# A change to a kernel

A Trainium2 kernel in Tile. Each change is traced through the code before it is run; then its result is given, and at the end why.

## The inputs

From the reference program:

~~~python
D_MODEL = 1024
BATCH = 1
SEQ = 2048
DEPTH = 1
DEC_BATCH = 8
DEC_SEQ = 8
PAST_LEN = 4096
PAGE_SIZE = 128
HEAD_DIM = 64
ATT_HEADS = (D_MODEL // 2) // HEAD_DIM
ATT_KV_HEADS = ATT_HEADS // 4
ATT_GROUP = ATT_HEADS // ATT_KV_HEADS
WINDOW = 128
ATT_BLOCK = WINDOW
ROPE_THETA = 10000.0
GLA_HEADS = 4
GLA_DK = (D_MODEL // 4) // GLA_HEADS
GLA_DV = (D_MODEL // 2) // GLA_HEADS
GLA_RANK = 16
GLA_GATE_TEMP = 16.0
GLA_CHUNK = 16
D_FF = 4 * D_MODEL
ATT_WIDTH = ATT_HEADS * HEAD_DIM
KV_WIDTH = ATT_KV_HEADS * HEAD_DIM
GLA_KW = GLA_HEADS * GLA_DK
GLA_VW = GLA_HEADS * GLA_DV
MIX_WIDTH = ATT_WIDTH + GLA_VW
IN_WIDTH = ATT_WIDTH + 2 * KV_WIDTH + 2 * GLA_KW + 2 * GLA_VW + GLA_RANK
EPS = 1e-6
kernel_name = "hymba_swa_sink_gla_sandwich_step"
_drawn_inputs = setup_inputs
def setup_inputs(seed: int = 0) -> dict:
    key = jax.random.key(seed)
    ks = jax.random.split(key, 20)
    nrm = jax.random.normal
    f32 = jnp.float32
    return {
        "x_prompt": nrm(ks[0], (BATCH, SEQ, D_MODEL), f32),
        "x_sample": nrm(ks[1], (DEC_BATCH, DEC_SEQ, D_MODEL), f32),
        "cache_k": nrm(ks[2], (DEPTH, DEC_BATCH, WINDOW, ATT_KV_HEADS, HEAD_DIM), f32),
        "cache_v": nrm(ks[3], (DEPTH, DEC_BATCH, WINDOW, ATT_KV_HEADS, HEAD_DIM), f32),
        "state_gla": nrm(ks[4], (DEPTH, DEC_BATCH, GLA_HEADS, GLA_DK, GLA_DV), f32),
        "w_in": nrm(ks[5], (DEPTH, D_MODEL, IN_WIDTH), f32) * D_MODEL ** -0.5,
        "w_gk2": nrm(ks[6], (DEPTH, GLA_RANK, GLA_KW), f32) * GLA_RANK ** -0.5,
        "b_gk": 0.02 * nrm(ks[7], (DEPTH, GLA_KW), f32),
        "g_gla": 1.0 + 0.05 * nrm(ks[8], (DEPTH, GLA_DV), f32),
        "sinks": 0.5 * nrm(ks[9], (DEPTH, ATT_HEADS), f32),
        "w_out": nrm(ks[10], (DEPTH, MIX_WIDTH, D_MODEL), f32) * MIX_WIDTH ** -0.5,
        "g_mix_pre": 1.0 + 0.05 * nrm(ks[11], (DEPTH, D_MODEL), f32),
        "g_mix_post": 1.0 + 0.05 * nrm(ks[12], (DEPTH, D_MODEL), f32),
        "g_ffn_pre": 1.0 + 0.05 * nrm(ks[13], (DEPTH, D_MODEL), f32),
        "g_ffn_post": 1.0 + 0.05 * nrm(ks[14], (DEPTH, D_MODEL), f32),
        "w_up": nrm(ks[15], (DEPTH, D_MODEL, D_FF), f32) * D_MODEL ** -0.5,
        "w_down": nrm(ks[16], (DEPTH, D_FF, D_MODEL), f32) * D_FF ** -0.5,
    }
def setup_inputs(seed=0):
    import zlib
    import numpy as np
    out = dict(_drawn_inputs(seed))
    spreads = {}
    factors = {'b_gk': 6.329, 'sinks': 8.0}
    for name, (base, spread) in spreads.items():
        noise = np.random.default_rng([zlib.crc32(name.encode()), seed]).standard_normal(out[name].shape)
        drawn = base * np.exp(spread * noise) if base else spread * noise
        out[name] = jnp.asarray(drawn.astype(out[name].dtype))
    for name, factor in factors.items():
        out[name] = (out[name] * factor).astype(out[name].dtype)
    return out
~~~

## The kernel

This version passes the check below. Parts that the changes do not touch are left out, as marked.

~~~python
from collections import deque
from contextlib import ExitStack
from itertools import chain, cycle, islice
import numpy as np
import concourse.bass as bass
import concourse.tile as tile
from concourse import mybir
from concourse.masks import make_identity
from concourse._compat import with_exitstack
F32 = mybir.dt.float32
F32R = mybir.dt.float32r
U8 = mybir.dt.uint8
# ... lines 13 to 17 left out
P = 128
D = 1024
KT = D // P
T = 2048
NB = T // P
# ... lines 23 to 25 left out
HD = 64
# ... lines 27 to 30 left out
NTILE = NB + 1
A_W = 768
A_N = 384
G_W = 1552
# ... lines 35 to 50 left out
G_EARLY, G_LATE = (3, 0), (1, 2)
# ... lines 52 to 58 left out
G_ORDER = (3, 0, 1, 2)
# ... lines 60 to 62 left out
B_ORDER = (*(j + b for j in range(4) for b in (0, 4)), NB, *(j + b for j in range(4) for b in (8, 12)))
def _level_tables(n, seg, levels):
    p = np.arange(n)
    k, t = p[:, None], p[None, :]
    same = (k // seg) == (t // seg)
    cols, masks = [], []
    for b in levels:
        start = t // (2 * b) * (2 * b)
        right = (t % (2 * b)) >= b
        cols.append(np.where(right, (k >= start + b) & (k <= t), (k > t) & (k < start + b)))
        mask = ((k // (2 * b)) == (t // (2 * b))) & ((k % (2 * b)) < b)
        masks.append(mask[:, right[0]])
    cols.append(same & (k <= t))
# ... lines 76 to 91 left out
    _, suf, msk = _level_tables(P, P, LEVELS)
# ... lines 93 to 112 left out
def f32(ap):
    return ap.bitcast(F32)
class InOrder:
    def __init__(self, tc, engine):
        self.tc, self.engine, self.last = tc, engine, None
    def __getattr__(self, name):
        call = getattr(self.engine, name)
        def queued(*a, **k):
            ins = call(*a, **k)
            if self.last is not None:
                how = mybir.DependencyInfo(mybir.DependencyClass.NoSync, mybir.DependencyReason.DATA)
                self.tc.add_manual_dep(ins.ins, self.last, how, reason="in order")
            self.last = ins.ins.name
            return ins
        return queued
@with_exitstack
def hybrid_step_kernel(ctx: ExitStack, tc: tile.TileContext, I, O):
# ... lines 130 to 138 left out
    nc.scalar.preload_act_table_set("natural_log_exp_and_others")
    def rows(i):
        return min(P, NTOK - i * P)
    def x_rows(i):
        return xp[i * P : (i + 1) * P, :] if i < NB else xs
    def y_rows(i):
        return yp[i * P : (i + 1) * P, :] if i < NB else ys
    te, ac, dv = (InOrder(tc, engine) for engine in (nc.tensor, nc.scalar, nc.vector))
    def open_pool(name, side="left"):
# ... lines 148 to 154 stand in the diff
    ps = ctx.enter_context(tc.tile_pool(name="ps", bufs=1, space=PSUM))
    cpool = ctx.enter_context(tc.tile_pool(name="cpool", bufs=1))
    dpool = ctx.enter_context(tc.tile_pool(name="dpool", bufs=1, space=DRAM))
    mix_d = [dpool.tile([P, KT, rows(i)], F32, name=f"mix_d{i}") for i in range(NTILE)]
    xt_d = [dpool.tile([P, 2, KT, rows(i)], F32, name=f"xt_d{i}") for i in range(NTILE)]
    h_d = [dpool.tile([P, 7, KT // 2, BT], F32, name=f"h_d{sb}") for sb in range(NSB)]
    s_d = [[dpool.tile([P, 7, BT], F32, name=f"s_d{sb}_{fc}") for fc in range(NFC)] for sb in range(NSB)]
    t_d = [dpool.tile([P, 4, 512], F32, name=f"t_d{fc}") for fc in range(NFC)]
    sm_d = dpool.tile([P, NFC, 2, 2 * NS], F32, name="sm_d")
    new_d = {name: dpool.tile([NS, P], F32, name=f"new_{name}") for name in "kv"}
    x1_d = [dpool.tile([rows(i), D], F32, name=f"x1_d{i}") for i in range(NTILE)]
# ... lines 166 to 179 left out
    def folded(out, p_, scalar=nc.scalar, vector=nc.vector):
        scalar.activation(out, p_[NS:], AF.Copy)
        vector.tensor_tensor(out, out, p_[:NS], op=ALU.add)
        return out
    def split_copy(hi, lo, src, vector=nc.vector):
        nc.scalar.activation(hi, src, AF.Copy)
        vector.tensor_tensor(lo, src, f32(hi), op=ALU.subtract)
    def split_gained(wh, wl, raw, k):
        g = gcol[:, k : k + 1]
        ac.activation(wh, raw, AF.Copy, scale=g)
        dv.scalar_tensor_tensor(wl, raw, g, f32(wh), op0=ALU.mult, op1=ALU.subtract)
    def load_raw(stg, k, c0, n, name, tag="w_raw", bufs=2):
        raw = stg.tile([P, n], F32, tag=tag, name=f"{name}_raw{k}", bufs=bufs)
        nc.sync.dma_start(raw, w_in[k * P : (k + 1) * P, c0 : c0 + n])
        return raw
    def three(ps, lh, ll, rh, rl, first, last, engine=nc.tensor):
        engine.matmul(ps, lh, rh, start=first, stop=False)
        engine.matmul(ps, lh, rl, start=False, stop=False)
        engine.matmul(ps, ll, rh, start=False, stop=last)
# ... lines 199 to 204 left out
    def open_gw(chunks):
        p_ = open_pool(f"g_w{chunks[0]}", "right")
        for c in chunks:
            gw[c] = (p_, *(p_.tile([P, KT, G_PAD[c]], F32R, tag=f"w{c}{u}", name=f"wg{c}_{u}") for u in range(2)))
        return p_
    def load_gw(c, k, *stage):
        return c, k, load_raw(sp, k, A_W + G_AT[c], g_width(c), f"wg{c}", *stage)
    def split_gw(c, k, raw):
        hi, lo = (t[:, k, : g_width(c)] for t in gw[c][1:])
        if c in G_LATE:
            split_gained(hi, lo, raw, k)
            return
        nc.gpsimd.tensor_tensor(raw, raw, gcol[:, k : k + 1].to_broadcast([P, g_width(c)]), op=ALU.mult)
        ac.activation(hi, raw, AF.Copy)
        nc.gpsimd.tensor_tensor(lo, raw, f32(hi), op=ALU.subtract)
# ... lines 220 to 234 left out
    def load_x(i):
        xs_in[i] = x = sp.tile([P, D], F32, tag="x", name=f"x_{i}", bufs=2)
# ... lines 237 to 241 left out
    def x_half(i, h, kind="d"):
# ... lines 243 to 245 left out
        kk = slice(h * 4, h * 4 + 4)
# ... lines 247 to 249 left out
        hi, lo = (t[:, kk, :n] for t in xTs[i])
        return (
            lambda: ac.activation(hi, pt[:, :, :n], AF.Copy),
            lambda: dv.tensor_tensor(lo, pt[:, :, :n], f32(hi), op=ALU.subtract),
        )
    def x_norm(i):
        n = rows(i)
        for u in range(2):
            stores.append((xt_d[i][:, u], f32(xTs[i][u][:, :, :n])))
        junk = sp.tile([P, D], mybir.dt.bfloat16, tag="kc", name=f"junk_{i}", bufs=1)
        ssq = sp.tile([P, 1], F32, tag="ssq", name=f"ssq_{i}", bufs=2)
        ac.activation(junk[:n], xs_in[i][:n], AF.Square, accum_out=ssq[:n])
        return lambda: rsqrt_mean(sp, rstd_all[:n, i : i + 1], ssq[:n], n, D, vector=dv)
# ... lines 263 to 266 left out
    def project(i, c, kind="a", wide=0):
        n = rows(i)
        xh, xl = xTs[i]
        p_ = bank([P, 512], kind, f"proj_{i}_{c}")
        proj[i, c] = p_
        cc = slice(c * A_N, (c + 1) * A_N)
        order = [(k, u) for u in range(3) for k in range(wide)] + [(k, u) for k in range(wide, KT) for u in range(3)]
        for k, u in order:
            x, w = ((xh, wh), (xh, wl), (xl, wh))[u]
            te.matmul(
                p_[:n, :A_N], x[:, k, :n], w[:, k, cc], start=k + u == 0, stop=k == KT - 1 and u == 2
# ... lines 278 to 281 left out
    def take_first(i):
        n = rows(i)
        qks[i] = sp.tile([P, 10, HD], F32, tag="qk", name=f"qk_{i}", bufs=2)
        scaled(qks[i].rearrange("p h d -> p (h d)")[:n, :A_N], i, proj.pop((i, 0))[:n, :A_N])
    def take_rest(i):
        n = rows(i)
        p_ = proj.pop((i, 1))
        w = 640 - A_N
        scaled(qks[i].rearrange("p h d -> p (h d)")[:n, A_N:640], i, p_[:n, :w])
        vps = p_[:n, w:A_N]
# ... lines 292 to 299 left out
        if i == NB - 1:
            vo = sp.tile([P, P], F32, tag="kc", name="vo", bufs=1)
            scaled(vo, i, p_[:n, w:A_N])
            stores.append((O["v_win_prompt"][0, 0].rearrange("w h d -> w (h d)"), vo))
        rs = rstd_all[:n, i : i + 1]
        return lambda: dv.scalar_tensor_tensor(vl, vps, rs, f32(vh), op0=ALU.mult, op1=ALU.subtract)
    def rotate(i, engine=nc.gpsimd):
        n = rows(i)
        qk, rope = qks.pop(i), ropes.pop(i)
# ... lines 309 to 328 left out
    half_of = slice(HD), slice(HD, P)
    def heads_T(i):
        n, rot = rows(i), rots.pop(i)
        if i == NB - 1:
            stores.append((O["k_win_prompt"][0, 0].rearrange("w h d -> w (h d)"), rot[:, 4].rearrange("p r d -> p (r d)")))
        if i == NB:
            for name, new in (("k", rot[:, 4].rearrange("p r d -> p (r d)")), ("v", vals[i])):
                stores.append((new_d[name], new[:NS]))
# ... lines 337 to 349 left out
        ks = sp.tile([P, 2, 2, P], F32R, tag="kh", name=f"kh_{i}", bufs=2)
        kl = sp.tile([P, 2, 2, P], F32R, tag="kl", name=f"kl_{i}", bufs=2)
        ac.activation(qs[0][half_of[0]], pq[half_of[0]], AF.Copy, scale=-0.125)
        for r in range(2):
            ac.activation(ks[half_of[r], r, 1, :], pk[half_of[r]], AF.Copy)
            if i > 0:
                nc.gpsimd.tensor_copy(ks[half_of[1 - r], r, 1, :], f32(ks[half_of[r], r, 1, :]))
            else:
                ac.activation(ks[half_of[1 - r], r, 1, :], pk[half_of[r]], AF.Copy)
        if i > 0:
            nc.gpsimd.tensor_copy(ks[:, :, 0, :], f32(heads[i - 1][1][:, :, 1, :]))
            nc.gpsimd.tensor_copy(kl[:, :, 0, :], f32(heads[i - 1][2][:, :, 1, :]))
        heads[i] = qs, ks, kl
        def lo(r):
            dv.tensor_tensor(kl[half_of[r], r, 1, :], pk[half_of[r]], f32(ks[half_of[r], r, 1, :]), op=ALU.subtract)
# ... lines 365 to 368 left out
        return {
            "lo0": lambda: lo(0),
            "hi1": lambda: ac.activation(qs[1][half_of[1]], pq[half_of[1]], AF.Copy, scale=-0.125),
            "lo1": lambda: lo(1),
        }
    def unit(i, r, jj, mo):
# ... lines 375 to 382 left out
        qs, ks, kl = heads[i]
        kh, kl = (t[:, r].rearrange("p a k -> p (a k)")[:, 2 * P - nk :] for t in (ks, kl))
# ... lines 385 to 421 left out
        both, hi, lo = ([v[:, r, u] for v in vs] for u in (slice(2), 0, 1))
        both = [v.rearrange("p u d -> p (u d)") for v in both]
        out = mo[rr, jj * 2 : jj * 2 + 2].rearrange("p j q -> p (j q)")
        if nkt == 1:
            te.matmul(av[:HD], hi[0], ph[:, 0], start=True, stop=False)
            te.matmul(av[:HD], hi[0], pl[:, 0], start=False, stop=False)
            te.matmul(av[:HD], lo[0], ph[:, 0], start=False, stop=True)
            yield
            ac.activation(out, av[:HD], AF.Copy)
        else:
            te.matmul(av, both[0], ph[:, 0], start=True, stop=False)
            for kt in range(2):
                te.matmul(av[:HD], hi[kt], pl[:, kt], start=False, stop=False)
# ... lines 435 to 440 left out
        if (r, jj) == (1, 1):
            stores.append((mix_d[i][:, 0:4, :], mo))
        yield
    def sample_unit(c, r, cached, kcs, mo):
        yield
        qs, kns = heads[NB]
        rr = slice(r * HD, (r + 1) * HD)
# ... lines 448 to 456 left out
        for b4 in range(4):
            b = c * 4 + b4
            lq = qs[rr, b].rearrange("p j t -> p (j t)")
            o_ = slice(b4 * 32, b4 * 32 + 32)
# ... lines 461 to 489 left out
        for b4 in range(4):
            o_ = slice(b4 * 32, b4 * 32 + 32)
# ... lines 492 to 497 left out
        if (c, r) == (1, 1):
            stores.append((mix_d[NB][:, 0:4, :], mo))
# ... lines 500 to 506 left out
    def projecting(i, xT, chunks, act=nc.scalar):
        n = rows(i)
        for c in chunks:
            p_ = bank([P, 512], "a", f"gproj_{i}_{c}")
            _, wh, wl = gw[c]
            products = ((xT[1], wh), (xT[1], wl)) if i == NB else ((xT[0], wh), (xT[0], wl), (xT[1], wh))
            for k in range(KT):
                for u, (x, w) in enumerate(products):
                    te.matmul(
                        p_[:, : g_width(c)], x[:, k, :], w[:, k, : g_width(c)],
# ... lines 517 to 522 left out
            src = folded(out, p_[:, : g_width(c)]) if i == NB else p_[:, : g_width(c)]
# ... lines 524 to 529 left out
    def load_consts():
        raw = [gp_pool.tile([P, G_W], F32, tag="gp", name=f"c_raw{u}", bufs=2) for u in range(2)]
# ... lines 532 to 535 left out
        at = [0]
# ... lines 537 to 558 left out
    def run(products, n=None):
        deque(products if n is None else islice(products, n), 0)
    def start():
        nonlocal sink
        raws = {}
        def raw(c, k):
            tag, bufs = stages[(c * KT + k) % len(stages)]
            raws[c, k] = load_raw(sp, k, c * A_N, A_N, f"wa{c}", tag, bufs)
        def split(c, k):
            cc = slice(c * A_N, (c + 1) * A_N)
# ... lines 569 to 637 left out
        te.matmul(pj, sel, sinkj, start=True, stop=True)
        ac.activation(sinkp, pj, AF.Copy)
        run(fill, A_LEAD)
    def split_some(n):
        for _ in range(min(n, len(weights))):
            c, k, raw, stage = weights.popleft()
# ... lines 644 to 646 left out
    early, late = (deque((c, k) for c in cs for k in range(KT)) for cs in (G_EARLY, G_LATE))
# ... lines 648 to 666 left out
    for i in range(NB):
# ... lines 668 to 695 left out
        def do(u, phase):
            for name, at in A_PLAN:
                if at == (u, phase) and name in todo:
                    todo.pop(name)()
        for u in range(4):
# ... lines 701 to 704 left out
            later = next(queue)
            next(later)
            run(fill, A_FILL[u][0])
            next(behind, None)
            next(behind, None)
            run(fill, A_FILL[u][1])
            if u < 2 and new:
                hi, todo[f"x{u}"] = x_half(i + 3, u)
                hi()
            elif u == 2:
                todo.update(heads_T(i + 1))
            do(u, "X")
            run(fill, A_FILL[u][2])
# ... lines 718 to 725 left out
            behind, now, ahead = now, ahead, later
# ... lines 727 to 729 left out
    fill = chain(fill, *(projecting(t, gxTs[t], G_LATE, ac) for t in G_FIRST))
    for n in range(4):
        later = next(queue, None)
# ... lines 733 to 736 left out
        run(fill, 10)
# ... lines 738 to 742 left out
        if later:
            next(later)
        run(fill, 13)
# ... lines 746 to 751 left out
        behind, now, ahead = now, ahead, later
    next(behind)
    run(fill, 8)
    run(behind)
    store()
    run(fill)
# ... lines 758 to 776 left out
    befores, afters = places("before", [P, 2, P]), places("after", [P, 2, P])
    qks = places("qk", [P, 2, 2, P], 2)
    zts, lhs, lls = places("zt", [P, 256], 2), places("lh", [P, 256], 2, F32R), places("ll", [P, 256], 2, F32R)
    def x_place(name, shape=(P, KT, P), kind=F32R):
        return [sp.tile(list(shape), kind, tag=f"gx{u}", name=f"gx{u}_{name}", bufs=2) for u in range(2)]
    x_first = x_place(G_NEXT[0])
# ... lines 783 to 809 left out
        for _ in range(S_WAIT[0] if i == NB else 1):
# ... lines 811 to 847 left out
    def leveled(xk, xq, dec, qk, l, b, n):
        dl, dr = halves(dec[:, :, l, :], b)
        if xk is not None:
            nc.vector.tensor_tensor(halves(xk[:, :, l, :n], b)[0], dl, halves(qk[:, :, 0, :], b)[0], op=ALU.mult)
        qr = halves(qk[:, :, 1, :], b)[1]
        for r in range(2):
            rr = slice(r * HD, (r + 1) * HD)
# ... lines 855 to 857 left out
    def level_sums(before, after, dec, l, b):
        left, right = halves(dec[:, :, l, :], b)
        (bl, br), al = halves(before, b), halves(after, b)[0]
# ... lines 861 to 878 left out
    def finish_out(i, og_src, sg, n, kind):
# ... lines 880 to 891 left out
        for _ in range(S_WAIT[1] if i == NB else 1):
# ... lines 893 to 896 left out
        if i == NB - 1:
            hi, lo = late_mix
            nc.vector.tensor_copy(hi, pt)
            nc.vector.tensor_tensor(lo, pt, f32(hi), op=ALU.subtract)
        else:
            mo = next(mos)
            nc.scalar.activation(mo[:, :, :n], pt[:, :, :n], AF.Copy)
            nc.sync.dma_start(mix_d[i][:, 4:8, :], mo[:, :, :n])
    def decayed(i, gp):
        assert (i, 3) in projected
        parts = yield from decays(i, gp, P)
# ... lines 908 to 911 left out
        before, after = next(befores), next(afters)
        nc.vector.tensor_copy(before, tT)
        nc.gpsimd.memset(after, 0.0)
        pre[i] = *parts[1:], before, after
    def gla(i, gp, og=iter(())):
        assert {(i, 0), (i, 1)} <= projected
        lh, ll, before, after = pre.pop(i)
# ... lines 919 to 925 left out
        te.matmul(e_, suf, lh, start=True, stop=False)
        te.matmul(e_, suf, ll, start=False, stop=True)
        ex = nc.scalar.activation(kd, e_, AF.Exp, scale=1.0 / 16)
        nc.gpsimd.tensor_tensor(kd, kd, gp[:, 256:512], op=ALU.mult)
        with tc.issue_after(ex.ins):
            sg = gate(i, gp, P)
        at = AT
        put_diagonal(i, at, gp, P)
        for l, b in enumerate(LEVELS):
            level_sums(before, after, dec, l, b)
            leveled(XK if l else None, XQ, dec, qk, l, b, P)
        yield G_FILL[1], 2
        following = decayed(i + 1, gps[i + 1]) if i < NB - 1 else iter(())
# ... lines 939 to 942 left out
        for l0 in range(0, NL, 2):
# ... lines 944 to 946 left out
            for l in range(l0, min(l0 + 2, NL)):
                for g in range(2):
                    hh = slice(2 * g, 2 * g + 2)
# ... lines 950 to 953 left out
                    for u, uu in enumerate(half_of):
# ... lines 955 to 966 left out
            for l in range(l0, min(l0 + 2, NL)):
                if l == NL - 1:
                    for g in range(2):
                        hh = slice(2 * g, 2 * g + 2)
                        nc.scalar.activation(at[:HD, hh, HD:], gm[half_of[g], l - l0, hh], AF.Copy)
                    continue
                for u, uu in enumerate(half_of):
                    put_level(at[uu, :, uu], gm[uu, l - l0, :, u * 32 : u * 32 + 32], msk[uu, l, u * 32 : u * 32 + 32], LEVELS[l], HD)
        So, Sn = S[i % 2], S[(i + 1) % 2]
        for g in range(2):
            for r in range(2):
                rr, cc = slice(r * HD, (r + 1) * HD), slice(r * P, (r + 1) * P)
                nc.vector.scalar_tensor_tensor(
                    Sn[rr, g, cc], So[rr, g, cc], dec[rr, g, NL, P - 1 : P], ds[rr, g],
# ... lines 981 to 984 left out
        for g in range(2):
            hh = slice(2 * g, 2 * g + 2)
# ... lines 987 to 992 left out
        ogs_of[i] = og = finish_out(i, lambda h: o_[:, h, :], sg, P, "e")
        if i == NB - 1:
            yield from og
# ... lines 996 to 1000 left out
    def gla_sample(gp):
# ... lines 1002 to 1006 left out
        _, lh, ll = yield from decays(i, gp, NS, "b")
# ... lines 1008 to 1022 left out
        for l, b in enumerate(S_LEVELS):
            leveled(s_xk, s_xq, s_dec, qk, l, b, NS)
        for r in range(2):
            rr = slice(r * HD, (r + 1) * HD)
# ... lines 1027 to 1033 left out
        for l, b in enumerate(S_LEVELS):
# ... lines 1035 to 1041 left out
        for g in range(2):
            oe = bank([P, 2, NS], "b", f"s_oe{g}")
            for b in range(DB):
                bb = slice(b * DT, (b + 1) * DT)
# ... lines 1046 to 1049 left out
            for b2 in range(DB // 2):
# ... lines 1051 to 1055 left out
                for u in range(2):
                    for r, rr in enumerate(half_of):
                        h = 2 * g + r
                        te.matmul(ds[rr, u], s_kx[:, u, rr], gv[:, h * P : (h + 1) * P], start=True, stop=True)
                dst = s0[:, b2 * 2 : b2 * 2 + 2, :]
                nc.vector.tensor_tensor(dst, dst, ds, op=ALU.add)
            nc.sync.dma_start(O["gla_sample"][0, :, 2 * g : 2 * g + 2].rearrange("b h k v -> (h k) b v"), s0)
            if g == 0:
                nc.sync.dma_start(s0, state[1])
                for _ in range(S_WAIT[2]):
                    yield
        yield
        ob = bank([P, 4, P], "b", "s_ob")
# ... lines 1069 to 1076 stand in the diff
        nc.sync.dma_start(f32(m[:, 0, :ks, :n]), mix_d[i][:, :ks])
        if i == NB:
            split_copy(m[:, 1, :, :NS], m[:, 1, :, NS:], f32(m[:, 0, :, :NS]))
            return m[:, 1], None
        split_copy(m[:, 1, :ks, :n], m[:, 2, :ks, :n], f32(m[:, 0, :ks, :n]))
        parts = [[m[:, u, k, :n] for k in range(ks)] for u in (1, 2)]
        if i == NB - 1:
# ... lines 1084 to 1093 stand in the diff
                    products = [(mh[:, k], w) for w in wo[k]]
                else:
                    products = (mh[k], wo[k][0]), (mh[k], wo[k][1]), (ml[k], wo[k][0])
                for u, (x, w) in enumerate(products):
                    te.matmul(p_, x, w[:, cc], start=k + u == 0, stop=k == KT - 1 and u == len(products) - 1)
                    yield
            banks.append(p_)
    def out_proj(i):
        banks = []
        for _ in out_projecting(nc.tensor, i, banks):
            pass
        return banks
    def load_wo(ks, c):
        parts = [gw[c][0].tile([P, 3, D], F32R, tag=f"w{c}{u}", name=f"wo{u}_{c}") for u in range(2)]
        if len(ks) == 2:
            late_mix.extend(t[:, 2, :512].rearrange("p (h t) -> p h t", h=4) for t in parts)
        for n, k in enumerate(ks):
            wo[k] = [t[:, n, :] for t in parts]
            raw = raws[k % 4]
            if k < 4:
                for r in range(2):
                    e0 = r * 256 + k * HD
                    nc.sync.dma_start(raw[r * HD : (r + 1) * HD], w_out[e0 : e0 + HD, :])
            else:
                nc.sync.dma_start(raw, w_out[k * P : (k + 1) * P, :])
            split_copy(*wo[k], raw)
            yield
    def products():
        xT = {G_NEXT[0]: load_T(G_NEXT[0], x_first)}
# ... lines 1123 to 1129 stand in the diff
                        next(loads, None)
# ... lines 1131 to 1151 stand in the diff
    gps[NB] = gp_s
    for i in range(NB):
        parts = [gla(i, gps[i], ogs_of.pop(i - 1, iter(())))]
        if i == 0:
            parts = [(n or (12, True) for n in decayed(i, gps[i])), *parts]
        for n, free in chain.from_iterable(parts):
            deque(islice(fill, n // 2), 0)
            for _ in range(free):
                next(side, None)
# ... lines 1161 to 1169 left out
    H = {}
    def h_place(sb, p):
        H[p] = [h_pools[p].tile([P, KT // 2, BT], F32R, tag=f"h{p}{u}", name=f"H{p}{u}_{sb}", bufs=1) for u in range(2)]
    def open_pools(to, names, label, side="left"):
        to.update({name: open_pool(f"{label}_{name}", side) for name in names})
    def close_pools(pools, names=None):
        for name in list(pools)[::-1] if names is None else names[::-1]:
            pools.pop(name).release()
# ... lines 1178 to 1180 left out
    open_pools(U, ("raw", "xs", "ah", "al", "bh", "bl", "st1", "t"), "u")
# ... lines 1182 to 1190 left out
    gpost, gpre = (t_place(u, [P, D], name) for u, name in enumerate(("gpost", "gpre")))
    for t, name in ((gpost, "g_mix_post"), (gpre, "g_ffn_pre")):
        nc.sync.dma_start(t, I[name][0].partition_broadcast(P))
    def load_x(i, sync=nc.sync):
        if i == B_ORDER[-1]:
            x = s_first[:, 4:6].rearrange("p a t -> p (a t)")
            return x, sync.dma_start(x, x_rows(i))
        x = R["x"].tile([P, D], F32, tag="x", name=f"bx_{i}", bufs=2)
        return x, sync.dma_start(x[: rows(i)], x_rows(i))
# ... lines 1200 to 1207 stand in the diff
        at, pair = B_ORDER.index(i), i in B_ORDER[-2:]
        x = res_x.pop(i, None) or load_x(i)[0]
        ssq = ends[at % 2]
        if i == B_ORDER[-1]:
            x1 = s_second[:, 4:6].rearrange("p a t -> p (a t)")
        else:
            x1 = hs_pool.tile([P, D], F32, tag=f"h{at % 2}", name=f"x1_{i}", bufs=1)
        if i == NB:
            banks = [folded(x1[:NS, c * 512 : (c + 1) * 512], p_) for c, p_ in enumerate(banks)]
# ... lines 1217 to 1219 left out
        for c in range(2):
            cc = slice(c * 512, (c + 1) * 512)
            scalar.activation(junk[:n, cc], banks[c][:n], AF.Square, accum_out=ssq[:n, c : c + 1])
        vector.tensor_tensor(ssq[:n, 0:1], ssq[:n, 0:1], ssq[:n, 1:2], op=ALU.add)
        rs = ssq[:, 3:5]
        rsqrt_mean(edge, rs[:n, 0:1], ssq[:n, 0:1], n, D, vector=vector)
        yield
        for c in range(2):
            cc = slice(c * 512, (c + 1) * 512)
            vector.scalar_tensor_tensor(
                x1[:n, cc], banks[c][:n], rs[:n, 0:1], gpost[:n, cc], op0=ALU.mult, op1=ALU.mult
# ... lines 1231 to 1235 left out
        rsqrt_mean(edge, rs[:n, 1:2], ssq[:n, 2:3], n, D, vector=vector)
# ... lines 1237 to 1240 left out
        q = slice(j * P, (j + 1) * P)
        if pair:
            sums[i] = t_place(0, [P, 2, BT], "ht_last") if second else s_second[:, 2:4]
        elif i < NB and not second and i:
            sums_place(sb, j)
        for h in range(2):
            kk = slice(h * 4, h * 4 + 4)
            if kinds is None:
                pt = next_bank("cdce", f"xnT_{i}_{h}")
            else:
                pt = bank([P, 512], kinds[h], f"xnT_{i}_{h}")
# ... lines 1252 to 1254 left out
            if i == NB:
                split_copy(xsT[:, kk, :NS], xsT[:, kk, NS:], pt[:, :, :NS], vector)
                continue
            if pair:
# ... lines 1259 to 1262 left out
            if sb == 0 and not second:
                split_copy(H[h + 1][0][:, :, q], H[h + 1][1][:, :, q], pt, vector)
        if pair:
            part = slice(2, 3) if second else slice(0, 2)
# ... lines 1267 to 1269 left out
        if pair and second:
            (a0, a1), (a6, a2) = ([sums[u][:, h] for h in range(2)] for u in B_ORDER[-2:])
# ... lines 1272 to 1278 left out
        if i == NB or not second or pair:
# ... lines 1280 to 1282 left out
        kept = slice(2 * (sb == 0), 7)
        sync.dma_start(h_d[sb][:, kept, :, q], ht[:, kept])
    h_raws = {}
    def fetch_h(sb, p, staged=False):
# ... lines 1287 to 1291 left out
        for u, raw in enumerate(h_raws[p]):
            sy.dma_start(raw, h_d[sb][:, p - 1, 2 * u : 2 * u + 2])
    def split_h(p, staged=None):
        if staged is not None:
            h_place(staged, p)
        for u, raw in enumerate(h_raws.pop(p)):
            split_by(ac, dv, *(t[:, 2 * u : 2 * u + 2] for t in H[p]), raw)
    raws, halves_ = {}, {}
    def load_up(g):
# ... lines 1301 to 1303 left out
        raws[g] = [
            (hs_pool if other else U["raw"]).tile(
                [P, KT // 2, FC], F32, tag=f"{'h' if other else 'raw'}{c}", name=f"raw{c}_{g}", bufs=1
# ... lines 1307 to 1309 left out
        for c, raw in enumerate(raws[g]):
            sy.dma_start(raw, src[:, 4 * c : 4 * c + 4])
    def split_by(scalar, vector, hi, lo, src):
        scalar.activation(hi, src, AF.Copy)
        vector.tensor_tensor(lo, src, f32(hi), op=ALU.subtract)
    def split_up(g, which, scalar=ac, vector=dv):
# ... lines 1316 to 1319 left out
        split_by(scalar, vector, *parts, raws[g][which][:, :, :w])
    def quarters(g):
        return [[raw[:, :, u * P : (u + 1) * P] for u in range(2)] for raw in raws[g]]
# ... lines 1323 to 1325 left out
        dv.tensor_tensor(t[:, :, 0], a21, a22, op=ALU.add)
        dv.tensor_tensor(t[:, :, 1], a11, a21, op=ALU.subtract)
    def sums_24(g):
        (a11, a21), (a12, a22) = quarters(g)
        t = sums[g]
        dv.tensor_tensor(t[:, :, 0], t[:, :, 0], a11, op=ALU.subtract)
        dv.tensor_tensor(t[:, :, 1], a12, t[:, :, 0], op=ALU.subtract)
    def split_sums(g, n):
        halves_[g, n] = parts = [
# ... lines 1335 to 1343 stand in the diff
            split_up(0, 1, nc.scalar, nc.vector)
            (a11, a21), (a12, a22) = quarters(0)
            halves_[0, 13] = [
                U[f"s13{u}"].tile([P, KT // 2, 2, P], F32R, tag="s", name=f"s13{u}_0", bufs=1) for u in "hl"
            ]
            nc.vector.tensor_tensor(a22, a21, a22, op=ALU.add)
            nc.vector.tensor_tensor(a21, a11, a21, op=ALU.subtract)
            for n_, src in enumerate((a22, a21)):
                split_by(nc.scalar, nc.vector, *(t[:, :, n_] for t in halves_[0, 13]), src)
            nc.vector.tensor_tensor(a22, a22, a11, op=ALU.subtract)
            nc.vector.tensor_tensor(a12, a12, a22, op=ALU.subtract)
    res = residual(*early.pop(0), sync=sy)
    run(res, 5)
    mh, ml = mixes.pop(B_ORDER[-1], None) or load_mix(B_ORDER[-1])
    last_banks = [next_bank("aabb", f"out_{B_ORDER[-1]}_{c}") for c in range(2)]
    for k in range(KT):
        for c in range(2):
            for u, (x, w) in enumerate(((mh[k], wo[k][0]), (mh[k], wo[k][1]), (ml[k], wo[k][0]))):
                te.matmul(
                    last_banks[c], x, w[:, c * 512 : (c + 1) * 512], start=k + u == 0, stop=k == KT - 1 and u == 2,
                    skip_group_check=True,
                )
    for p_ in w_pools[::-1]:
        p_.release()
# ... lines 1368 to 1372 left out
    run(res)
    res_11 = residual(*early.pop(0), ac, dv, te, sy)
    run(res_11, 3)
    fetch_h(0, 6)
    s_first, s_second = (U[f"st{u}"].tile([P, 7, BT], F32, tag="st", name=f"st_{u}", bufs=1) for u in range(2))
    res_x[B_ORDER[-1]] = load_x(B_ORDER[-1], sy)[0]
# ... lines 1379 to 1381 left out
    run(res_11, 1)
# ... lines 1383 to 1386 left out
    res = residual(B_ORDER[-1], last_banks, ac, dv, te, sy, "ec")
    def weight(g, p, u, k):
# ... lines 1389 to 1392 left out
        return t[:, k, (slice(P), slice(P, FC), slice(FC))[cols]]
    t_raws, first_sums = {}, sum(g < NFC for g, _ in SUM_AT)
    def load_down(k):
        fc, half = divmod(k, 2)
        t_raws[k] = t = t_place(half, [P, 2, 2, FC], f"t_{k}")
        cols = slice(half * FC, (half + 1) * FC)
# ... lines 1399 to 1401 left out
    def sum_down(g, at):
        if (g, at) not in SUM_AT:
# ... lines 1404 to 1406 left out
        t = t_raws.pop(k).rearrange("p u c d -> p (u c) d")
# ... lines 1408 to 1412 left out
    def squared(t, src=None):
        ac.activation(t, t if src is None else src, AF.Relu)
        ac.activation(t, t, AF.Square)
    kept = []
    def up(g, before):
# ... lines 1418 to 1420 left out
        X, Z, Y, V = (bank([P, BT], kind, f"u{kind}_{g}") for kind in ("ab"[first], "c", "ba"[first], "de"[g % 2]))
        sam = bank([P, BT], "b", f"sam_{fc}") if sb == 0 else None
        for p in UP_FIRST if first else UP_ORDER:
            if 0 < p < 8:
                out = {1: X, 2: X, 5: Z, 3: Z, 7: V, 4: V, 6: Y}[p]
                hi, lo = H[p]
                for k in range(KT // 2):
                    for u, (a, b) in enumerate(((0, hi), (0, lo), (1, hi))):
                        te.matmul(
                            out, weight(g, p, a, k), b[:, k], start=p in (1, 5, 7, 6) and k + u == 0,
                            stop=k == KT // 2 - 1 and u == 2, skip_group_check=True,
# ... lines 1432 to 1434 left out
            elif sb == 0 and p < 9:
                sample_up(fc, p // 8, sam)
            if p == 1:
# ... lines 1438 to 1449 left out
                elif more:
                    sums_13(g + 1)
                if g == 1:
                    run(res)
# ... lines 1454 to 1458 left out
            elif p == 5:
                if g % NFC != 1:
                    ac.activation(s[:, 3], Z, AF.Copy)
                if first:
                    run(res, 1)
                    split_h(3)
            elif p == 7:
# ... lines 1466 to 1471 left out
                if first:
                    run(res, 1)
                elif more:
                    split_sums(g + 1, 13)
            elif p == 0 and first:
                run(res_11)
                load_up(1)
                run(res, 1)
            elif p == 0 and more:
                split_up(g + 1, 0)
            elif p == 6:
# ... lines 1483 to 1487 left out
                elif more:
                    sums_24(g + 1)
            elif p == 3:
# ... lines 1491 to 1494 left out
                if first:
                    split_up(1, 0)
                    run(res, 1)
            elif p == 8 and sb == 0:
                both = U["sam"].tile([P, FC], F32, tag="sam", name=f"both_{fc}", bufs=1)
                ac.activation(both, sam[:, :FC], AF.Copy)
                if first:
                    run(res, 1)
            elif p == 2:
                squared(s[:, 0], X)
                if first:
# ... lines 1506 to 1509 left out
                    for n, src in enumerate((a22, a12)):
# ... lines 1511 to 1513 left out
            elif p == 9 and sb == 0:
# ... lines 1515 to 1520 left out
        if first:
            sums_13(1)
            split_sums(1, 13)
            run(res, 1)
# ... lines 1525 to 1540 left out
        def end():
# ... lines 1542 to 1549 left out
            else:
                kept.append(s)
        return end()
    def sample_up(fc, c, sam):
        for k in range(KT // 2):
            for u in range(2):
                te.matmul(
                    sam[:, :FC], xsT[:, 4 * c + k, :], weight(fc, 8 * c, u, k), start=c + k + u == 0,
                    stop=c == 1 and k == KT // 2 - 1 and u == 1, skip_group_check=True,
# ... lines 1559 to 1568 left out
    def down_place(n, which):
        home, tag = ((("raw", "raw0"), ("xs", "x"), ("h", "h1"), ("bh", "w")), (("raw", "raw1"), ("h", "h0"), ("ah", "w"), ("bl", "w")))[which][n % 4]
# ... lines 1571 to 1573 left out
    def down_fetch(n):
# ... lines 1575 to 1578 left out
        raw_parts[n] = [f32(lo) for hi, lo in parts[n]]
# ... lines 1580 to 1587 left out
    def down_split(n, scalar=ac, vector=dv):
        if n < len(units):
            for (hi, lo), raw in zip(parts[n], raw_parts.pop(n)):
                split_by(scalar, vector, hi, lo, raw)
    end = iter(())
# ... lines 1593 to 1598 left out
    for p in H_LATE[::-1]:
        h_pools.pop(p).release()
# ... lines 1601 to 1607 left out
    def squares(i, src, dd, out):
        junk = Dp["j"].tile([P, D], mybir.dt.bfloat16, tag="junk", name=f"fjunk_{i}_{dd.start}", bufs=1)
        ac.activation(junk[: rows(i), dd], src, AF.Square, accum_out=out)
    one, two = slice(0, 512), slice(512, D)
    x1s = {}
    def load_x1(i):
        if i >= 12 and i < NB:
            x1s[i] = Dp["lx"].tile([P, D], F32, tag=f"lx{i % 4}", name=f"lx1_{i}", bufs=1)
        else:
            x1s[i] = Dp["x1"].tile([P, D], F32, tag="x1", name=f"fx1_{i}", bufs=6)
        sy.dma_start(x1s[i][: rows(i)], x1_d[i])
    def finish(i, fi):
        n = rows(i)
        ssq = Dp["n"].tile([P, 1], F32, tag="fssq", name=f"fssq_{i}", bufs=2)
        squares(i, fi[:n], slice(0, D), ssq[:n])
        rs = Dp["n"].tile([P, 1], F32, tag="frs", name=f"frs_{i}", bufs=2)
        rsqrt_mean(Dp["n"], rs[:n], ssq[:n], n, D, vector=dv)
# ... lines 1625 to 1627 left out
        add(fi[:n], fi[:n], x1s.pop(i)[:n])
# ... lines 1629 to 1631 left out
    def prepare_last(i, j, fi):
        x1 = x1s.pop(i)
        ssq = Dp["n"].tile([P, 4], F32, tag="lssq", name=f"lssq_{i}", bufs=4)
        squares(i, fi[:, two], two, ssq[:, 1:2])
        fg = Dp["fa"].tile([P, D], F32, tag=f"f{j}", name=f"lfg_{i}", bufs=1)
        dv.tensor_tensor(fg[:, two], fi[:, two], gpost[:, two], op=ALU.mult)
        dv.tensor_scalar(ssq[:, 2:3], ssq[:, 1:2], 1.0 / D, EPS, op0=ALU.mult, op1=ALU.add)
        ending[i] = x1, fg, ssq
        yield
    def finish_last(i, fi):
# ... lines 1642 to 1644 left out
        ac.activation(ssq[:, 3:4], ssq[:, 0:1], AF.Ln, scale=1.0 / D, bias=ssq[:, 2:3])
# ... lines 1646 to 1653 left out
    def gather(sb, p, j, f, p_):
        a, b = sb * 8 + j, sb * 8 + 4 + j
        for i, at, home in ((a, 1, "fa"), (b, 6, "fb")):
            if p == at:
                f[i] = Dp[home].tile([P, D], F32, tag=f"f{j}", name=f"f_{i}", bufs=1)
        fa, fb = f.get(a), f[b]
        if p == 6:
            ac.activation(fb[:, two], p_, AF.Copy)
            yield 0.1
        elif p == 1:
            add(fb[:, two], fb[:, two], p_)
            ac.activation(fa[:, one], p_, AF.Copy)
            yield 0.7
        elif p == 5:
            add(fa[:, two], fb[:, two], p_)
            yield 0.7
        elif p == 7:
            add(fb[:, one], fb[:, two], p_)
            yield 0.7
            add(fb[:, two], fa[:, two], p_)
            yield 0.7
        elif p == 2:
            add(fa[:, one], fa[:, one], p_)
            yield 0.7
        elif p == 3:
            add(fa[:, two], fa[:, two], p_)
            yield 0.7
        else:
            add(fb[:, one], fb[:, one], p_)
            yield 0.7
    def gather_sample(p, f, p_):
        if p == 1:
            f[NB] = Dp["fs"].tile([P, D], F32, name="fs")
            for cc in (one, two):
                ac.activation(f[NB][:, cc], p_, AF.Copy)
        else:
            cc = one if p == 2 else two
            add(f[NB][:, cc], f[NB][:, cc], p_)
        yield 0.7
        if p == 3:
            fs = Dp["fs"].tile([NS, D], F32, name="fs_fold")
# ... lines 1695 to 1701 left out
    def down_products(n, j):
        sb, p, fc = units[n]
        (sh, sl), (th, tl) = parts[n]
        q = slice(j * P, (j + 1) * P)
        three(banks[j], sh[:, q], sl[:, q], th, tl, fc == 0, fc == NFC - 1, te)
    for n, (sb, p, fc) in enumerate(units):
        if fc == 0:
            banks = [down_bank(f"dn_{sb}_{p}_{j}") for j in range(4)]
            sam = bank([P, 512], "e", f"dsam_{p}") if sb == 0 and p in (1, 2, 3, 5) else None
        if n == len(units) - 3:
            for m in range(1, 3):
                down_split(n + m)
            deque(chain.from_iterable([*todo, *slow]), 0)
# ... lines 1715 to 1758 left out
        for _ in range(1 + (sb == 1 and p == late)):
# ... lines 1760 to 1779 left out
def kernel(**inputs):
# ... lines 1781 to 1783 left out
    arrays, ins, outs = {}, {}, {}
    given = {name: np.ascontiguousarray(inputs[name]) for name in _INS}
    for name, a in {**given, **_constants()}.items():
        arrays[f"in_{name}"] = a
        ins[name] = nc.dram_tensor(f"in_{name}", a.shape, mybir.dt.from_np(a.dtype), kind="ExternalInput").ap()
    for name, shape in _OUTS:
        outs[name] = nc.dram_tensor(f"out_{name}", shape, F32, kind="ExternalOutput").ap()
# ... lines 1791 to 1794 left out
~~~

## The check

Each version is built for the chip and then run in the instruction-level simulator with its race detector on. The run must end, and the outputs must be finite and agree with the reference within bounds. A version can fail by a data race, a semaphore race, a deadlock, NaN or inf, wrong values, a read of memory that it has not written, or a refusal by the build. The simulator fills memory that was never written with NaN and refuses most reads of bytes that still belong to an earlier tile. Tile gives a tile its slot at its first write; tiles of one tag take their slots in the order in which the code first writes them, while other ready work may be reordered; a deadlock over slots is found when the kernel is built.

## Change 1, to the kernel above

~~~diff
--- before.py
+++ after.py
@@ -148,7 +148,7 @@
         return tc.alloc_tile_pool(name=name, bufs=1, side=side, reuse_waits="tile")
     def bank(shape, kind, name):
         return ps.tile(shape, F32, tag=kind, name=name, bufs=1 if kind in "de" else 2)
-    turns = {"aabb": 0, "cdce": 0}
+    turns = {"aabb": 0, "cdce": 0, "cc": 0}
     def next_bank(kinds, name):
         turns[kinds] += 1
         return bank([P, 512], kinds[(turns[kinds] - 1) % len(kinds)], name)
@@ -1069,8 +1069,17 @@
         for h in range(4):
             te.transpose(ob[:NS, h, :], s_oT[:, h, :], ident)
         yield from finish_out(i, lambda h: ob[:NS, h, :], sg, NS, "b")
-    def load_mix(i):
+    def first_mixes():
+        for i in B_ORDER[:2]:
+            mixes[i] = load_mix(i)
+            yield
+    def load_mix(i, lo=None, hi=None):
         n = rows(i)
+        if lo is not None:
+            lo, hi = (t.rearrange("p (k t) -> p k t", k=KT) for t in (lo, hi))
+            nc.sync.dma_start(f32(lo), mix_d[i])
+            split_copy(hi, lo, f32(lo))
+            return [[t[:, k, :] for k in range(KT)] for t in (hi, lo)]
         p_, c = gw[G_ORDER[0]][0], G_ORDER[0]
         m = p_.tile([P, 3, KT, P], F32R, tag=f"w{c}{(B_ORDER.index(i) + 1) % 2}", name=f"mt_{i}")
         ks = KT // 2 if i == NB - 1 else KT
@@ -1084,10 +1093,10 @@
             for t, late in zip(parts, late_mix):
                 t.extend(late[:, h, :] for h in range(4))
         return parts
-    def out_projecting(te, i, banks):
+    def out_projecting(te, i, banks, kinds="aabb"):
         mh, ml = mixes.pop(i, None) or load_mix(i)
         for c in range(2):
-            p_ = next_bank("aabb", f"out_{i}_{c}")
+            p_ = next_bank(kinds, f"out_{i}_{c}")
             cc = slice(c * 512, (c + 1) * 512)
             for k in range(KT):
                 if i == NB:
@@ -1123,7 +1132,7 @@
         for i, after in zip(G_NEXT, (*G_NEXT[1:], None)):
             if after is not None:
                 xT[after] = load_T(after, x_place(after))
-            loads = iter(())
+            loads, later = iter(()), iter(())
             for c, ks in zip(G_ORDER, WO_PARTS):
                 for n, _ in enumerate(projecting(i, xT[i], (c,))):
                     if n % 8 == 4:
@@ -1131,21 +1140,38 @@
                     yield
                 if after is None:
                     deque(loads, 0)
-                    if not raws:
-                        raws.extend(x_place("raw", (P, D), F32))
+                    if c == G_ORDER[0]:
+                        spare.extend(x_place("raw", (P, D)))
+                        raws.extend(f32(t) for t in spare)
                         raws.extend((s0_place.rearrange("p b v -> p (b v)"), gp_s[:, :D]))
-                    loads = load_wo(ks, c)
-                    if c == G_ORDER[1]:
-                        mixes.update((j, load_mix(j)) for j in B_ORDER[:2])
+                        loads = first_mixes()
+                    elif c == G_ORDER[1]:
+                        loads = load_wo(ks, c)
+                    else:
+                        later = chain(later, load_wo(ks, c))
         deque(loads, 0)
         deque(side, 0)
-        for i, after in zip(B_ORDER, B_ORDER[2:4]):
-            banks = []
-            early.append((i, banks))
-            yield from out_projecting(te, i, banks)
-            if i == B_ORDER[0]:
-                mixes[after] = load_mix(after)
-    wo, pre, ogs_of, mixes, raws, late_mix = {}, {}, {}, {}, [], []
+        pair, third = B_ORDER[:2], B_ORDER[2]
+        pairs = [(mixes.pop(i), [next_bank("aabb", f"out_{i}_{c}") for c in range(2)]) for i in pair]
+        early.extend((i, banks) for i, (_, banks) in zip(pair, pairs))
+        for k in range(KT):
+            for (mh, ml), banks in pairs:
+                if k < 5 and banks is pairs[0][1]:
+                    next(later)
+                elif k == 5 and banks is pairs[0][1]:
+                    mixes[third] = load_mix(third, *spare)
+                for c, p_ in enumerate(banks):
+                    cc = slice(c * 512, (c + 1) * 512)
+                    for u, (x, w) in enumerate(((mh[k], wo[k][0]), (mh[k], wo[k][1]), (ml[k], wo[k][0]))):
+                        te.matmul(
+                            p_, x, w[:, cc], start=k + u == 0, stop=k == KT - 1 and u == 2, skip_group_check=True
+                        )
+                        yield
+        mixes[B_ORDER[3]] = load_mix(B_ORDER[3])
+        banks = []
+        early.append((third, banks))
+        yield from out_projecting(te, third, banks, "cc")
+    wo, pre, ogs_of, mixes, raws, late_mix, spare = {}, {}, {}, {}, [], [], []
     early = []
     fill = products()
     side = iter(())
@@ -1200,8 +1226,6 @@
     res_x = {}
     for i in B_ORDER[:2]:
         res_x[i], loaded = load_x(i)
-    with tc.issue_after(loaded.ins):
-        mixes[B_ORDER[3]] = load_mix(B_ORDER[3])
     sy = InOrder(tc, nc.sync)
     def residual(i, banks, scalar=nc.scalar, vector=nc.vector, tensor=nc.tensor, sync=nc.sync, kinds=None):
         n = rows(i)
@@ -1335,9 +1359,10 @@
             U[f"s{n}{'hl'[u]}"].tile([P, KT // 2, 2, P], F32R, tag="s", name=f"s{n}{u}_{g}", bufs=1) for u in range(2)
         ]
         split_by(ac, dv, *parts, sums[g])
-    for n, i in enumerate(B_ORDER[2:-1]):
+    run(residual(*early.pop(0), kinds="de"))
+    for n, i in enumerate(B_ORDER[3:-1], 1):
         early.append((i, out_proj(i)))
-        run(residual(*early.pop(0)))
+        run(residual(*early.pop(0), kinds="de" if n == 1 else None))
         if n == len(B_ORDER) - 5:
             load_up(0)
             split_up(0, 0, nc.scalar, nc.vector)
~~~

### Trace

1. Hunks in order.
 - `turns` gains key "cc", so `next_bank` can hand out two "c" banks.
 - `first_mixes` wraps two `load_mix` calls. `load_mix` gains a path that takes two [P, D] tiles.
 - `out_projecting` gains `kinds`.
 - `products`: `spare` becomes an F32R pair on tags gx0/gx1, and `raws` views it as F32. The mixes are loaded earlier and part of `load_wo` is deferred into `later`. Tiles 0 and 4 are projected interleaved by k, then tile 1 into "cc".
 - The `issue_after` load of `mixes[B_ORDER[3]]` is removed and moved into `products`.
 - The residual loop starts one tile later, with "de" transposes for its first two residuals.

2. Indices. `B_ORDER` is 0,4,1,5,2,6,3,7,16,8,12,9,13,10,14,11,15. So `pair` = (0,4), `third` = 1 and `B_ORDER[3]` = 5.

3. Is every `wo[k]` written before its matmul? `WO_PARTS` is not printed. A `load_wo` tile is [P, 3, D], at most three k per chunk, and `late_mix` takes row 2 of the two-k chunk. Chunk 3's tags w30/w31 go to the mixes, so the printed structure fits empty, 3, 3, 2.
 - The new code drops `load_wo` for `c == G_ORDER[0]`. The old code overwrote that chunk's slots with `mt_` tiles anyway, so no weights could live there.
 - `loads` covers chunk 0 and is drained during or after chunk 1.
 - `later` holds 3+2 = 5 yields, and `if k < 5 and banks is pairs[0][1]: next(later)` calls five times. With ascending parts, k=0 writes wo[3], k=1 wo[4], k=2 wo[5], k=3 wo[6] and k=4 wo[7]. k=3 reads wo[3], written three trips before, and k=7 reads wo[7].
 The unseen constant is the only loose point.

4. Do the staging buffers clash? `raws[k % 4]`: spare[0] serves k=0,4 and spare[1] serves k=1,5. Their last writes come at loop k=1 and k=2. `load_mix(third, *spare)` is traced at k=5, after those, and its DMA into `f32(lo)` touches the same tile objects, so the WAR wait against `split_copy(*wo[k], raw)` is generated. raws[2] and raws[3] (s0, `gp_s`) serve the deferred k=6, 7 and 3 after `deque(side, 0)`. k=2 is loaded at the same place in `products` as before.

5. Is the in-place split legal? `split_copy(hi, lo, f32(lo))`: ScalarE writes `hi` from `lo`, then VectorE does `lo = f32(lo) - f32(hi)`. Output and first input coincide exactly, element for element. The Trainium skill warns about partial overlap in 2-port modes of single-source ops; this is a two-tensor op with full overlap, so each element is read before its own write. Both inputs start at partition 0, so the quadrant hang does not apply. Sizes: KT*P = 1024 = D, and rows(1) = 128, so `mix_d[1]` matches [P, 8, 128]. The tile is F32R for the matmul, and both halves are written through F32R outputs.

6. Mix slots. `mt_0` takes w31 ((0+1)%2), `mt_4` takes w30, `mt_5` takes w30 ((3+1)%2). `mixes[B_ORDER[3]] = load_mix(...)` is traced after the pair loop, when every reader of `mt_4` is traced, so the slot frees. `mt_2` (index 4) takes w31 after `mt_0`, and `mt_6` takes w30 after `out_proj(5)`. Chunk 3's weights were last read by `projecting` of c=3, before `first_mixes` is made.

7. Are the mix rows in DRAM written first? `first_mixes` advances at n=4 and n=12 of chunk 0 of the last tile, about nineteen and eleven products earlier than before. `mix_d[4]` rows 4:8 come from `finish_out(4)`. If the last tile of `G_NEXT` is 15, `gla(15)` asserts its chunk 0, while `finish_out(4)` is advanced in `gla(5)`. The fill amounts are unseen; the shift is small against ten tiles. Tiles 1 and 5 load later still.

8. PSUM in `products`. The pair takes a,a,b,b at calls 1-4 of "aabb". The second list is created after `deque(side, 0)`, so the sample's "b" tiles are already traced. The old code also held a,a,b,b until the residuals, but its b,b started 48 products in; now they start 6 in. The four groups are interleaved yet each sits in its own bank, with `start=k + u == 0` once per bank, so by the Trainium skill's zero-region rule none clears another's bits.

9. Can "cc" deadlock? Tile 1's two banks hold both "c" slots until `residual(1)`. A recurrence tile on "c" traced after them would wait for ever on the in-order `te` chain. Tile 1 begins after 96 pair products, exactly where the old fill ended; whether that falls inside the recurrence depends on unprinted fill counts. The last recurrence output uses "e". Nothing printed shows a "c" request after it.

10. Residual side. `early` = [0, 4, 1].
 - `residual(0, "de")` takes d and e, avoiding c, and leaves [4, 1].
 - n=1: `out_proj(5)` takes a,a, freed by residual(0); residual(4) uses "de".
 - n=2: `out_proj(2)` takes b,b, freed by residual(4). residual(1) uses "cdce": its h=0 transpose asks for a c while tile 1 holds both, but the last reads of `banks[c]` (`scalar_tensor_tensor` into x1) are traced earlier in the same generator, so the slot frees.
 - n=3: `out_proj(6)` wants a,a held by tile 5, whose residual is traced afterwards. Does this stall? `out_proj` runs on plain `nc.tensor`, and residual(5) needs nothing from tile 6, so it may be scheduled first and frees a,a. Nothing chains the two.
 - n=12 is tile `B_ORDER[14]` as before, so `load_up(0)` keeps its place. n=13 is the last trip, and two entries remain for the two `early.pop(0)` calls after it.
 - "cdce" loses four calls, a whole cycle, so its later phase is unchanged.

11. Does `late_mix` exist in time? `finish_out(15)` runs `hi, lo = late_mix`. It is extended when the two-k `load_wo` starts, now at the pair's k=3, 36 products after the projections. If the fill is behind that when tile 15 finishes, the unpack fails at build. `gla(15)` ends with `yield from og`, and its own fill steps precede that; the counts are unprinted.

12. Remaining names. `spare` and `mixes` are bound before `fill = products()`. `raws` is rebound to a dict only after the fill's uses. `loaded` remains assigned and unused. The x loads of tiles 0 and 4 keep their slots. `spare` lives in `sp`; its release lies in unprinted lines, and accesses to it are tracked by tile.

13. Weighing. No printed line gives a certain fault. The riskiest new access is tile 1's hold on both "c" banks across the start of the residuals; `kinds="de" if n == 1 else None`, together with the earlier `kinds="de"`, closes it, and the reads before the transposes in residual(1) free the slots. Lesser risks are the pace of the fill against `late_mix` (a build failure) and against the recurrence's "c" banks (a deadlock). A pass is forecast.

Verdict before the run: it passes the check (chance of passing: 77 in 100).

### Result

The version deadlocked.

~~~text
DeadlockException: Deadlock detected!
Tile ub_0_11074 (needed by I-11079, InstMatmult from kernel.py::121) is waiting for a slot of tag 'b' of pool 'ps' (bufs=2); all of that tag's slots are held by out_15_0_10939, out_15_1_10940.
If the tiles on a line above must be live at the same time, raise bufs= for their tag or give some of them another tag.
  line 1816, in kernel: with tile.TileContext(nc) as tc:
~~~

## Trying a fix

The message says `ub_0`, a "b" bank of `up(0)`, finds both "b" slots held by `out_15_0` and `out_15_1`, the `last_banks`. Before the change, `next_bank("aabb", ...)` served 16 tiles before tile 15: 32 calls, so calls 33 and 34 gave a,a. Sending tile 1 to "cc" leaves 30, so calls 31 and 32 give b,b. The reads that free them belong to `residual(B_ORDER[-1], last_banks, ac, dv, te, sy, "ec")`, a generator advanced by `run(res, 1)` inside `up(0)`; the in-order engine chains likely put them behind the matmul into `ub_0`. `kinds="aabb"` no longer covering tile 1 set it off. The repair can return tile 15 to a,a and tile 11 to b,b. Starting the turn at 2 does both; forcing only `last_banks` to "a" would collide with tile 11. The "cdce" turn loses four calls, a whole cycle.

~~~diff
--- before.py
+++ after.py
@@ -149,5 +149,5 @@
     def bank(shape, kind, name):
         return ps.tile(shape, F32, tag=kind, name=name, bufs=1 if kind in "de" else 2)
-    turns = {"aabb": 0, "cdce": 0, "cc": 0}
+    turns = {"aabb": 2, "cdce": 0, "cc": 0}
     def next_bank(kinds, name):
         turns[kinds] += 1
~~~

Tile 0 takes b,b, tile 4 a,a, tile 5 b,b after `residual(0)`, and the alternation ends with tile 11 on b,b and tile 15 on a,a, as in the passing kernel, so `ub_0` can get a slot. Tile 1 keeps "cc". The new risk is that the pair now asks for "b" before "a" inside the recurrence, though it soon holds all four either way. A second fault in the later reads or races could still show. Chance of passing: 83 in 100.

The patched version was refused by the build.

~~~text
DOES NOT COMPILE: [INTERNAL_ERROR] [NCC_INLA001] Unhandled exception with message: === BIR verification failed ===
Reason: Instruction output is consumed by FP32r matmult I-9608 but is not rounded to FP32r
Instruction: I-9247
Opcode: DMACopy
Instruction Source: (DMACopy: I-9247)Source Kernel "kernel:"File "kernel.py",line 1125
Output index: 0
Argument AP:
Access Pattern: [[1024,64],[1,1024]]
Offset: 0
Memory Location: {gx1_raw_9135}@SB<0,99872>(128x4096)#Internal DebugInfo: <gx1_raw_9135||[128, 1024]>
[cut]
~~~

### A second try, on top of the first

The run shows the first fault gone: tile scheduling passed, and a fault it hid now shows, in the build. The message names a `DMACopy` over 64 partitions into `gx1_raw`, consumed by an FP32r matmul. That is `raw[r * HD : (r + 1) * HD]` in `load_wo` at k=1, where `raws[1]` is an F32 view of `spare[1]`. `load_mix(third, *spare)` makes the same tile tile 1's `hi`, which `te.matmul` reads. The split rewrites it first, but the build likely judges every writer of the tile; the rest is cut. The change's F32R `spare` set it off. `spare[0]`, the `lo`, has the same slip. A repair can give tile 1 halves that no DMA writes. Fresh F32R tiles on gx0/gx1 can take the finished last `xT` slots, with `raws[0]` staging.

~~~diff
--- before.py
+++ after.py
@@ -1077,7 +1077,7 @@
         n = rows(i)
         if lo is not None:
-            lo, hi = (t.rearrange("p (k t) -> p k t", k=KT) for t in (lo, hi))
-            nc.sync.dma_start(f32(lo), mix_d[i])
-            split_copy(hi, lo, f32(lo))
+            raw = raws[0].rearrange("p (k t) -> p k t", k=KT)
+            nc.sync.dma_start(raw, mix_d[i])
+            split_copy(hi, lo, raw)
             return [[t[:, k, :] for k in range(KT)] for t in (hi, lo)]
         p_, c = gw[G_ORDER[0]][0], G_ORDER[0]
@@ -1142,6 +1142,5 @@
                     deque(loads, 0)
                     if c == G_ORDER[0]:
-                        spare.extend(x_place("raw", (P, D)))
-                        raws.extend(f32(t) for t in spare)
+                        raws.extend(x_place("raw", (P, D), F32))
                         raws.extend((s0_place.rearrange("p b v -> p (b v)"), gp_s[:, :D]))
                         loads = first_mixes()
@@ -1160,5 +1159,5 @@
                     next(later)
                 elif k == 5 and banks is pairs[0][1]:
-                    mixes[third] = load_mix(third, *spare)
+                    mixes[third] = load_mix(third, *x_place("third"))
                 for c, p_ in enumerate(banks):
                     cc = slice(c * 512, (c + 1) * 512)
@@ -1172,5 +1171,5 @@
         early.append((third, banks))
         yield from out_projecting(te, third, banks, "cc")
-    wo, pre, ogs_of, mixes, raws, late_mix, spare = {}, {}, {}, {}, [], [], []
+    wo, pre, ogs_of, mixes, raws, late_mix = {}, {}, {}, {}, [], []
     early = []
     fill = products()
~~~

Weights and mix rows now land only in F32 tiles, and tile 1's matmuls read only tiles written by F32R splits, so the refusal should go. The new tiles need the second of two slots per gx tag; the last `xT` is projected before the pair starts, so no cycle is expected, and no space is added. `raws[0]` was last used at k=4, and its reuse is tracked. Another refusal behind the cut message, or a race in the simulator, remains possible. Chance of passing: 82 in 100.

The patched version passed the check.

The runs confirm the a/b phase and that separating the staging from tile 1's halves clears the refusal; the patched version was not run on a chip. They do not confirm "halves that no DMA writes". "only in F32 tiles" is false: `nc.sync.dma_start(f32(m[:, 0, :ks, :n]), …)` fills F32R tiles. The patch cures both faults, giving up the reuse of `spare`; the switch from in-place splitting was never tested alone. The collision with tile 11 that the first try forecast for forcing only `last_banks` to "a" was not tested.

## Why change 1 failed

A rotating chooser assigns a bank by how many calls came before. The fixed order of thirty-two calls had kept the last tile off tag "b", which `ub_0` asks for. The exact cycle stays likely, since parts of `up` are not printed.

The second rule is the verifier's, as the message puts it: an instruction output that is consumed by an FP32r matmul must be rounded to FP32r. The original `x_place("raw", (P, D), F32)` staged the weights in tiles that no matmul reads, so their DMAs never met that rule. The change made one pair of tiles serve both uses. The split does write `hi` after the weight DMAs, yet the build reported one of them. Which writers it weighs is not settled by the runs.

On a chip. The build stops while the instructions are being ordered, so no program exists and nothing reaches a chip.

The trace in hindsight. Step 10 counted the calls that "cdce" loses but never those that "aabb" loses, although it had just assigned a,a to `out_proj(5)` and b,b to `out_proj(2)`. Carried on, that alternation gives n=13 "a" and `last_banks` "b". No step visited `last_banks` or `up`, where `"ab"[first]`, `sam` and `run(res, 1)` point to the clash; the order in `UP_FIRST` is not printed.

Steps 4 and 5 looked at the shared tiles for order and overlap. Step 5's "both halves are written through F32R outputs" left out the F32 weight DMAs into the same tiles, which step 4 had listed. Step 13's "No printed line gives a certain fault" is wrong at least for this one: the lines that stage weights in `spare` and then feed it to a matmul are all printed.

Step 13 ranked the "cc" hold as the riskiest access. It stays in the patched version, as does the `late_mix` timing of step 11, and neither stopped it. The recounts of 96 products and four "cdce" calls hold.

To carry over. When a change alters the number of calls to a rotating PSUM bank chooser, count the calls up to the last tile that takes its turn. Check that its tag is still not the one the next phase requests while that tile's reads are queued behind it. When a staging tile becomes a matmul operand, check what its earlier DMAs wrote into it.
